# A change to a kernel

A Trainium2 kernel in raw Bass. Each change is traced through the code before it is run; then its result is given, and at the end why.

## The inputs

From the reference program:

~~~python
D_MODEL = 1024
BATCH = 1
SEQ = 256
DEPTH = 2
GRID_W = 64
CTX_LEN = 256
N_EVEN = (DEPTH + 1) // 2
N_ODD = DEPTH // 2
N_MOD = 6
FNET_GROUPS = 4
FNET_GROUP_DIM = 128
FNET_WIDTH = FNET_GROUPS * FNET_GROUP_DIM
NA_HEADS = 8
NA_HEAD_DIM = 64
NA_WIDTH = NA_HEADS * NA_HEAD_DIM
NA_KH_MAX = 8
NA_KW = 16
EVEN_IN_WIDTH = FNET_WIDTH + 3 * NA_WIDTH
EVEN_MIX_WIDTH = FNET_WIDTH + NA_WIDTH
GQA_Q_HEADS = 12
GQA_KV_HEADS = 3
GQA_HEAD_DIM = 64
GQA_Q_WIDTH = GQA_Q_HEADS * GQA_HEAD_DIM
GQA_KV_WIDTH = GQA_KV_HEADS * GQA_HEAD_DIM
Q_BLOCK = 128
ROPE_THETA = 10000.0
S5_GROUPS = 16
S5_GROUP_DIM = 16
S5_WIDTH = S5_GROUPS * S5_GROUP_DIM
S5_STATE = 64
S5_DT_MIN = 0.001
S5_DT_MAX = 0.1
ODD_IN_WIDTH = GQA_Q_WIDTH + 2 * GQA_KV_WIDTH + S5_WIDTH
ODD_MIX_WIDTH = GQA_Q_WIDTH + S5_WIDTH
D_FF_DENSE = 2816
N_EXPERTS = 8
TOP_K = 2
D_FF_EXPERT = 3584
EPS = 1e-6
NEG_INF = -1e30
kernel_name = 'hybrid_fourier_natten_gqa_s5_moe_dit'
~~~

The reference program's inputs, by name, type and shape:

~~~text
x: float32 [1, 256, 1024]
c: float32 [1, 1024]
ctx: float32 [1, 256, 1024]
c_ctx: float32 [1024]
ev_mod_w: float32 [1, 1024, 6144]
ev_mod_b: float32 [1, 6144]
ev_norm_mix: float32 [1, 1024]
ev_norm_ffn: float32 [1, 1024]
ev_w_in: float32 [1, 1024, 2048]
ev_q_gain: float32 [1, 64]
ev_k_gain: float32 [1, 64]
ev_rpb: float32 [1, 8, 15, 31]
ev_w_out: float32 [1, 1024, 1024]
ev_ffn_w1: float32 [1, 1024, 2816]
ev_ffn_w3: float32 [1, 1024, 2816]
ev_ffn_w2: float32 [1, 2816, 1024]
od_mod_w: float32 [1, 1024, 6144]
od_mod_b: float32 [1, 6144]
od_norm_mix: float32 [1, 1024]
od_norm_ffn: float32 [1, 1024]
od_w_in: float32 [1, 1024, 1408]
od_q_gain: float32 [1, 64]
od_k_gain: float32 [1, 64]
od_s5_a_re: float32 [1, 2, 16, 64]
od_s5_a_im: float32 [1, 2, 16, 64]
od_s5_log_step: float32 [1, 2, 16]
od_s5_b_re: float32 [1, 2, 16, 64, 16]
od_s5_b_im: float32 [1, 2, 16, 64, 16]
od_s5_c_re: float32 [1, 2, 16, 16, 64]
od_s5_c_im: float32 [1, 2, 16, 16, 64]
od_s5_d: float32 [1, 256]
od_s5_glu_w: float32 [1, 256, 256]
od_s5_glu_b: float32 [1, 256]
od_w_out: float32 [1, 1024, 1024]
od_router_w: float32 [1, 1024, 8]
od_router_b: float32 [1, 8]
od_exp_w1: float32 [1, 8, 1024, 3584]
od_exp_w3: float32 [1, 8, 1024, 3584]
od_exp_w2: float32 [1, 8, 3584, 1024]
~~~

## The kernel

This version passes the check below. Parts that the changes do not touch are left out, as marked.

~~~python
from contextlib import ExitStack
import numpy as np
import concourse.bass as bass
from concourse import mybir
F32 = mybir.dt.float32
F32R = mybir.dt.float32r
I32 = mybir.dt.int32
ALU = mybir.AluOpType
ACT = mybir.ActivationFunctionType
AX = mybir.AxisListType.X
P = 128
D = 1024
# ... lines 13 to 31 left out
FG = [6, 6, 6, 4]
# ... lines 33 to 61 left out
RES_FFN = 8 * len(FG)
C_ID, C_REV, C_TRI, C_ONE, C_IOTA, C_MASK, C_COS, C_SIN = 0, 128, 256, 384, 512, 640, 704, 832
# ... lines 64 to 107 left out
def build(nc, a, out):
    ctx = ExitStack()
    with ctx:
# ... lines 111 to 114 left out
        bank = [ctx.enter_context(nc.psum_tensor(f"bank{i}", [P, 512], F32)) for i in range(8)]
# ... lines 116 to 162 left out
        ident = cst[:, C_ID:C_ID + P]
# ... lines 164 to 259 left out
        qk_turned, qk_act, qk_dve = sem("qk_turned"), sem("qk_act"), sem("qk_dve")
# ... lines 261 to 269 left out
        gate_psum, gate_ready = sem("gate_psum"), sem("gate_ready")
        res_psum, res_gated, res_done = sem("res_psum"), sem("res_gated"), sem("res_done")
# ... lines 272 to 280 left out
        pad_ready, lag_psum, lag_ready, we_turned, we_act, we_dve, u_turned, ut_act, ut_dve = (
            sem("pad_ready"), sem("lag_psum"), sem("lag_ready"), sem("we_turned"), sem("we_act"), sem("we_dve"),
            sem("u_turned"), sem("ut_act"), sem("ut_dve"))
        u_act, u_dve = sem("u_act"), sem("u_dve")
        s5_e, s5_e_used, s5_prev, s5_y, y_turned, y5s_ready = (
            sem("s5_e"), sem("s5_e_used"), sem("s5_prev"), sem("s5_y"), sem("y_turned"), sem("y5s_ready"))
# ... lines 287 to 344 left out
        NORMS = [(0, M_SH1, M_SC1, 4, 0), (0, M_SH2, M_SC2, 4, 8),
                 (1, M_SH1, M_SC1, 4, 8 + RES_FFN), (1, M_SH2, M_SC2, 2, 12 + RES_FFN)]
# ... lines 347 to 378 left out
        def _(sp):
# ... lines 380 to 409 left out
                else:
                    load(S_FFN + j, a["ffn_down"][2 * what[1] + what[2]], FG[what[1]] // 2 * 512)
            for n in range(3):
                load(S_IN_O + n, a["od_in"][n], IN_COLS[n][1] * DC // 2)
            sp.wait_ge(unit_done, F_UNITS)
            for i in range(2):
                sp.wait_ge(prod_saved[i], 16 * PAIRS)
            sp.dma_start(W_ET, scr_wet).then_inc(wet_landed, 16)
            sp.dma_start(W_O, scr_wo).then_inc(wo_landed, 16)
            sp.wait_ge(rot_saved, 16)
            sp.dma_start(S[:, 4608:6656], scr_rot).then_inc(rot_landed, 16)
            load(S_IN_O + 3, a["od_in"][3], IN_COLS[3][1] * DC // 2)
            sp.wait_ge(in_copied, 12)
            for s in range(2):
                sp.dma_start(scr_u[SEQ * s:SEQ * s + SEQ, :].rearrange("(t p) c -> p t c", p=P),
                             un[:, 2 - 2 * s:4 - 2 * s, :]).then_inc(u_saved, 16)
            sp.wait_ge(u_saved, 32)
            sp.dma_start(U, scr_u.rearrange("(a b) c -> a b c", b=CHUNK)).then_inc(u_landed, 16)
            sp.wait_ge(lag_ready, 1)
            sp.dma_start(scr_lag, lag.rearrange("p h m -> p (h m)")).then_inc(lag_saved, 16)
            sp.wait_ge(lag_saved, 16)
            for b in range(CHUNK):
                src = bass.AP(scr_lag.tensor, (CHUNK - 1 - b) * S5_DIM,
                              [[480, S5_DIM], [240, 2], [480 * S5_DIM, 8], [1, CHUNK * S5_DIM]])
                sp.dma_start(s5T[16 * b:16 * b + 16, :].rearrange("p (h x m) -> p h x m", h=2, x=8),
                             src).then_inc(t_landed, 16)
            for n in range(2):
                load(S_OUT_O + n, a["od_out"][n])
            def expert_half(e, n, u, wait):
                h = (2 * S_MOE + u) % HALVES
                if wait:
                    sp.wait_ge(unit_done, F_UNITS + E_UNITS * n + u - HALVES + 1)
                    sp.sem_inc(halves_reused, 1)
                sp.dma_start(ring[:, h, :], a["experts"][bass.ds(e, 1), u]
                             .rearrange("o p n -> p (o n)")).then_inc(half_landed[h], 16)
            def expert_weights(rnd):
                for u in range(HALVES):
                    if rnd == 0:
                        sp.wait_ge(*read(S_MOE - RING + u // 2))
                    expert_half(0, NE * rnd, u, rnd > 0)
                with sp.Fori(0, NE - 1) as e:
                    for u in range(HALVES, E_UNITS):
                        expert_half(e, e + NE * rnd, u, True)
                    for u in range(HALVES):
                        expert_half(e + 1, e + 1 + NE * rnd, u, True)
                for u in range(HALVES, E_UNITS):
                    expert_half(NE - 1, NE - 1 + NE * rnd, u, True)
            expert_weights(0)
            sp.wait_ge(flag_ready, 1)
            crowded = sp.value_load(flag[0:1, 0:1], min_val=0, max_val=1)
            with sp.If(crowded > 0):
                expert_weights(1)
                sp.wait_ge(final_ready, 8)
            for k in range(2 * LAT_TILES):
                h, t = divmod(k, 2)
                sp.wait_ge(final_ready, k + 1)
                sp.dma_start(out[0, t * P:(t + 1) * P, h * 512:(h + 1) * 512],
                             X[:, t, h * 512:(h + 1) * 512]).then_inc(out_done, 16)
            sp.wait_ge(out_done, 16 * 2 * LAT_TILES)
        @block.tensor
        def _(pe):
            def modulation(s):
                wait_slot(pe, S_MOD[s])
                g = [s < hi for _, hi in MOD_GROUPS].index(True)
                lo, hi = MOD_GROUPS[g]
                o = mod_bank(g)
                at = 30 - 2 * (s - lo)
                w = slot(S_MOD[s]).rearrange("p (k n) -> p k n", k=DC)
                for i in range(2):
                    for j in range(4):
                        c = 4 * i + j
                        mm = pe.matmul(o[32 * j:32 * j + 32, :], silc[:, c, at:at + 32], w[:, c, :],
                                       start=(s == lo and i == 0), stop=(s == hi - 1 and i == 1))
                mm.then_inc(mod_psum, 1)
            def modulation_turn(g):
                pe.wait_ge(mod_row, g + 1)
                lo, hi = MOD_GROUPS[g]
                n = 2 * (hi - lo)
                o, at = mod_turn_bank(g)
                for j in range(4):
# ... lines 490 to 495 stand in the diff
                for c in range(DC):
                    k = DC * q + c
                    if k >= 4:
                        pe.wait_ge(ht_act if k % 2 == 0 else ht_dve, k // 2 - 1)
                    for t in range(tiles):
                        mm = pe.transpose(bank[k % 4 + (4 if q < 2 else 0)][:, t * P:(t + 1) * P], XN(q, t)[:, c * P:(c + 1) * P], ident)
                    mm.then_inc(xn_turned, 1)
            def wait_ht(q):
                pe.wait_ge(ht_act, DC // 2 * (q + 1))
                pe.wait_ge(ht_dve, DC // 2 * (q + 1))
            def w_in_even():
                for c in range(DC):
                    if (0, c) in UNDER_IN:
                        modulation(UNDER_IN[0, c])
                    if c % 4 == 0:
                        pe.wait_ge(win_lo, c // 4 + 1)
                    pe.wait_ge(h0_lo, c + 1)
                    w = [v.rearrange("p (k n) -> p k n", k=4)[:, c % 4, :] for v in in_half(c // 4)[2:4]]
                    for t in range(TILES):
                        h = [v[c][:, t * P:(t + 1) * P] for v in (h0r, h0l)]
                        for y, (i, k) in enumerate(PASSES):
                            mm = pe.matmul(bank[IN_BANK[t]][:, :], h[i], w[k], start=(c == 0 and y == 0),
                                           stop=(c == DC - 1 and y == 2))
                        if c == DC - 1:
                            mm.then_inc(in_psum, 1)
                    if c == 3:
                        mm.then_inc(win_used, 1)
                for j in range(4, 16):
                    n, t = divmod(j, 4)
                    if j == 12:
                        modulation_turn(1)
                    pe.wait_ge(*((in_copied, j - 3) if j < 8 else (in_normed, j - 7)))
                    for c in range(DC):
                        x = 2 * n + c // 4
                        if (j, c) in UNDER_IN:
                            modulation(UNDER_IN[j, c])
                        if t == 0 and c % 4 == 0:
                            pe.wait_ge(win_lo, x + 1)
                        w = [v.rearrange("p (k n) -> p k n", k=4)[:, c % 4, :] for v in in_half(x)[2:4]]
                        h = [v[c][:, t * P:(t + 1) * P] for v in (h0r, h0l)]
                        for y, (i, k) in enumerate(PASSES):
                            mm = pe.matmul(bank[IN_BANK[j % 4]][:, :], h[i], w[k], start=(c == 0 and y == 0),
                                           stop=(c == DC - 1 and y == 2))
                        if t == 3 and c % 4 == 3 and c < DC - 1:
                            mm.then_inc(win_used, 1)
                    mm.then_inc(in_psum, 1)
            def qk_turn_even():
                for j in range(8):
                    n, c = divmod(j, 4)
                    if j in UNDER_TURN:
                        modulation(UNDER_TURN[j])
                    if c == 0:
                        pe.wait_ge(in_normed, 4 * (n + 1))
                    if j >= 2:
                        pe.wait_ge(qk_act if j % 2 == 0 else qk_dve, j // 2)
                    for t in range(TILES):
                        mm = pe.transpose(bank[j % 2][:, t * P:(t + 1) * P],
                                          hn[:, 1 + n, t, c * P:(c + 1) * P], ident)
                    mm.then_inc(qk_turned, 1)
            def fourier():
                pe.wait_ge(in_copied, 8)
                pe.wait_ge(in_normed, 8)
                pe.wait_ge(dft_landed, 16)
                for u in range(9):
                    if u in UNDER_FOUR:
                        modulation(UNDER_FOUR[u])
                    if u < 8:
                        s, g = divmod(u, 4)
                        if u >= 2:
                            pe.wait_ge(four_t, u - 1)
                        for k in range(2):
                            mm = pe.matmul(bank[4 + u % 2][:, 0:2 * HALF_F], hn[:, 0, 2 * s + k, g * P:(g + 1) * P],
                                           dft[:, 2 * HALF_F * k:2 * HALF_F * (k + 1)], start=(k == 0), stop=(k == 1))
                        mm.then_inc(four_a, 1)
                    if u >= 1:
                        v = u - 1
                        pe.wait_ge(four_t, v + 1)
                        if v >= 2:
                            pe.wait_ge(four_o, v - 1)
                        for k in range(2):
# ... lines 576 to 579 left out
            def attention(steps, j0):
                n = len(steps)
                for r in range(n + 2):
# ... lines 583 to 596 left out
                    if 1 <= r <= n:
                        for h in range(2):
# ... lines 599 to 602 left out
                            for c in range(steps[r - 1][2] // P):
                                mm = pe.transpose(bank[3 + i % 2][:, c * P:(c + 1) * P],
                                                  prob[:, i % 3, c * P:(c + 1) * P], ident)
# ... lines 606 to 622 left out
            def gate_row(q, x):
# ... lines 624 to 626 left out
                if k >= 1:
                    pe.wait_ge(gate_ready, k)
                else:
                    pe.wait_ge(four_o, 8)
                for j in range(4):
                    c = m + 4 * half + j
                    mm = pe.matmul(bank[7][:, j * P:(j + 1) * P], mod[layer][:, c, s:s + 1].to_broadcast([P, P]), ident,
                                   start=True, stop=True)
                mm.then_inc(gate_psum, 1)
            def w_out(slot0, tiles, oTv, r0, gate):
                for b in range(2 * tiles):
                    t, half = divmod(b, 2)
                    if t == 0:
                        wait_slot(pe, slot0 + half)
                    w = slot(slot0 + half).rearrange("p (k n) -> p k n", k=DC)
                    if slot0 == S_OUT_E and b == 3:
                        pe.wait_ge(mod_ready, 1)
                    if b >= 4:
                        pe.wait_ge(res_gated, r0 + b - 3)
                    for c in range(DC):
                        mm = pe.matmul(bank[3 + b % 4][:, :], oTv[:, c, t * P:(t + 1) * P],
                                       w[:, c, :], start=(c == 0), stop=(c == DC - 1))
                    mm.then_inc(res_psum, 1)
                    if b < tiles and gate == 0:
                        gate_row(gate, b)
                    if b == 0 and gate == 2:
                        gate_row(3, 1)
            def dense_swiglu(r0):
                for u, what in enumerate(F_ORDER):
                    pe.wait_ge(split_lo, u + 1)
                    if what[0] == "up":
                        n, m = what[1:]
                        w = [part(i, 2 * S_FFN + u).rearrange("p (k n) -> p k n", k=DC) for i in range(2)]
                        if n:
                            pe.wait_ge(up_silu if m == 0 else g_full, 2 * n)
                        if n in (6 // 2, 12 // 2, 18 // 2):
                            pe.wait_ge(res_gated, r0 + 8 * (n // 3) - 2 + 2 * m)
                        if u == 0:
                            for c in range(DC):
                                pe.wait_ge(ht_lo, c + 1)
                                for f in range(2):
                                    for x, (i, j) in enumerate(PASSES):
                                        mm = pe.matmul(bank[f][:, :], w[i][:, c, f * P:(f + 1) * P],
                                                       hTr[:, j, c, :], start=(c == 0 and x == 0),
                                                       stop=(c == DC - 1 and x == 2))
                        for f in range(2) if u else ():
                            for c in range(DC):
                                for x, (i, j) in enumerate(PASSES):
                                    mm = pe.matmul(bank[2 * m + f][:, :], w[i][:, c, f * P:(f + 1) * P],
                                                   hTr[:, j, c, :], start=(c == 0 and x == 0),
                                                   stop=(c == DC - 1 and x == 2))
                    else:
                        q, d, kh = what[1:]
                        k0, ks = sum(FG[:q]), FG[q] // 2
                        w = [part(i, 2 * S_FFN + u, ks * 512).rearrange("p (k n) -> p k n", k=ks) for i in range(2)]
                        if d == 1:
                            if kh == 1:
                                continue
                            pe.wait_ge(split_lo, u + 2)
                            pe.wait_ge(g_full, k0 + FG[q])
                            both = [[part(i, 2 * S_FFN + u + x, ks * 512).rearrange("p (k n) -> p k n", k=ks)
                                     for x in range(2)] for i in range(2)]
                            for t in range(TILES):
                                for c in range(FG[q]):
                                    for x, (i, j) in enumerate(PASSES):
                                        mm = pe.matmul(bank[t][:, :], gTr[:, i, c, t * P:(t + 1) * P],
                                                       both[j][c // ks][:, c % ks, :],
                                                       start=(c == 0 and x == 0), stop=(c == FG[q] - 1 and x == 2))
                                mm.then_inc(*((down_tile, 1) if t < TILES - 1 else (unit_done, 2)))
                            continue
                        if kh == 0:
                            pe.wait_ge(*((res_gated, r0 + 8 * q - 4) if q else (gate_ready, 8)))
                        for k in range(ks):
                            c = ks * kh + k
                            pe.wait_ge(g_lo, k0 + c + 1)
                            for t in range(TILES):
                                for x, (i, j) in enumerate(PASSES):
                                    mm = pe.matmul(bank[t + 4][:, :], gTr[:, i, c, t * P:(t + 1) * P], w[j][:, k, :],
                                                   start=(c == 0 and x == 0), stop=(c == FG[q] - 1 and x == 2))
                    mm.then_inc(unit_done, 1)
                    if u < 4:
                        gate_row(1, u)
            pe.wait_ge(cond_ready, 1)
            pe.wait_ge(cst_landed, 16)
            for s in range(4):
                modulation(s)
# ... lines 713 to 718 stand in the diff
            pe.wait_ge(qk_act, 4)
            pe.wait_ge(qk_dve, 4)
            attention(EVEN_STEPS, 0)
# ... lines 722 to 727 stand in the diff
                wait_ht(2)
                for i, (n, t) in enumerate(IN_JOBS):
                    if t == 0:
                        wait_slot(pe, S_IN_O + n)
                    if i >= 4:
                        pe.wait_ge(*((in_copied, i + 5) if i < 8 else (in_normed, i + 1)))
                    w_ = IN_COLS[n][1]
                    h = 2 * ((S_IN_O + n) % RING)
                    w = ring[:, h:h + 2, 0:DC // 2 * w_].rearrange("p h (k n) -> p h k n", n=w_)
                    for c in range(DC):
                        mm = pe.matmul(bank[4 + i % 4][:, 0:w_], hT[:, c, t * P:(t + 1) * P], w[:, c // 4, c % 4, :],
                                       start=(c == 0), stop=(c == DC - 1))
                    mm.then_inc(in_psum, 1)
                    s5_between(i)
            def turn_odd():
                pe.wait_ge(lag_ready, 1)
                pe.wait_ge(s5_e_used, 2)
                for jj in range(6):
                    j = 8 + jj
# ... lines 747 to 752 stand in the diff
                        o = bank[j % 2][:, t * P:(t + 1) * P]
                        if jj < 3:
                            mm = pe.transpose(o, qn[:, t % 2, (2 * jj + t // 2) * P:(2 * jj + t // 2 + 1) * P], ident)
                        else:
                            mm = pe.transpose(o, kn[:, t, jj - 3, :, :].rearrange("p b d -> p (b d)"), ident)
                    mm.then_inc(qk_turned, 1)
            def turn_inputs(ks):
                if ks[0] == 0:
                    pe.wait_ge(wet_landed, 16)
                for k in ks:
                    if k >= 2:
                        pe.wait_ge(we_dve if k % 2 == 0 else we_act, k // 2)
                    for x in range(4):
                        mm = pe.transpose(bank[2 + k % 2][:, x * P:(x + 1) * P], w_et(2 * k + x // 2, x % 2), ident)
                    mm.then_inc(we_turned, 1)
            def turn_chunks():
                for g in range(S5_GROUPS):
                    if g % 8 == 0:
                        pe.wait_ge(u_act if g == 0 else u_dve, 1)
                    mm = pe.transpose(bank[g // 8][:, 64 * (g % 8):64 * (g % 8) + 64], U2[:, g, :], ident[0:64, 0:64])
                    if g % 8 == 7:
                        mm.then_inc(u_turned, 1)
            def lags():
                pe.wait_ge(s5_e_used, 1)
                pe.wait_ge(pad_ready, 1)
                pe.wait_ge(wo_landed, 16)
                for j in range(PAIRS):
                    o = bank[0][32 * (j % 4):32 * (j % 4) + 32, 240 * (j // 4):240 * (j // 4) + 240]
                    f, r = j, PAIRS + j
                    every = slice(0, P)
                    pe.matmul(o[:, 0:128], pad[:, 0, r, :], w_o(r, 0, 1, every), start=True, stop=False)
                    pe.matmul(o[:, 0:128], pad[:, 1, r, :], w_o(r, 1, 1, every), start=False, stop=False)
                    pe.matmul(o[:, 112:128], pad[:, 0, f, :], w_o(f, 0, 0, every)[:, 0:16], start=False, stop=False)
                    pe.matmul(o[:, 128:240], pad[:, 0, f, :], w_o(f, 0, 0, every)[:, 16:128], start=False, stop=False)
                    mm = pe.matmul(o[:, 112:240], pad[:, 1, f, :], w_o(f, 1, 0, every), start=False, stop=True)
                mm.then_inc(lag_psum, 1)
            def s5_local(d):
                if d == 0:
                    pe.wait_ge(ut_act, 2)
                    pe.wait_ge(ut_dve, 2)
                for j in range(PAIRS):
                    for i in range(2):
                        for c in range(2):
                            mm = pe.matmul(bank[2 * d + c][64 * i:64 * i + 64, 64 * j:64 * j + 64],
                                           W_E[:, PAIRS * d + j, c, 64 * i:64 * i + 64], UT[d][:, 2 * j + i, :],
                                           start=True, stop=True)
                mm.then_inc(s5_e, 1)
            def s5_between(i):
                if 3 <= i < 6:
                    turn_inputs((range(0, 4), range(4, 6), range(6, 8))[i - 3])
                if i == 6:
                    pe.wait_ge(we_act, 4)
                    pe.wait_ge(we_dve, 4)
                    turn_chunks()
                if i == 7:
                    s5_local(0)
                if i == 8:
                    s5_local(1)
                if i == 9:
                    lags()
            def s5_out(q):
                if q == 0:
                    pe.wait_ge(t_landed, 16 * CHUNK)
                    pe.wait_ge(s5_prev, 2)
                half = slice(64 * (q % 2), 64 * (q % 2) + 64)
                for x in range(5):
                    for j in range(4):
                        g = 4 * j + q
                        o = bank[6 + q % 2][32 * j:32 * j + 32, 128 * (q // 2):128 * (q // 2) + 128]
                        if x == 0:
                            mm = pe.matmul(o, UT[0][:, g, 32:64], s5T[:, 128 * g:128 * g + 128], start=True, stop=False)
                        else:
                            d, c = divmod(x - 1, 2)
                            u = PAIRS * d + g // 2
                            mm = pe.matmul(o, Sp[half, c, u, :], w_o(u, c, 1 - d, half), start=False, stop=(x == 4))
                if q == 3:
                    mm.then_inc(s5_y, 1)
            def s5_turn():
                pe.wait_ge(y5_gelu, 1)
                for b in range(CHUNK):
                    for h in range(2):
                        mm = pe.matmul(bank[7][64 * h:64 * h + 64, 64 * b:64 * b + 64],
                                       gel[:, 64 * b:64 * b + 64],
                                       ident.rearrange("p (l h a) -> p l h a", l=2, h=2)[:, :, h, :],
                                       start=True, stop=True)
                mm.then_inc(y_turned, 1)
            def glu():
                pe.wait_ge(glu_landed, 16)
                pe.wait_ge(y5s_ready, 1)
                for m in range(2):
                    for k in range(2):
                        mm = pe.matmul(bank[6][:, m * SEQ:(m + 1) * SEQ], gluw[:, k, m * P:(m + 1) * P], y5s[:, k, :],
                                       start=(k == 0), stop=(k == 1))
                mm.then_inc(glu_psum, 1)
            def s5_step(r):
                if 7 <= r < 9:
                    s5_out(2 * r - 14)
                    s5_out(2 * r - 13)
                if r == 9:
                    s5_turn()
                if r == 10:
# ... lines 854 to 861 stand in the diff
            pe.wait_ge(in_copied, 16)
            attention(ODD_STEPS, ATTN_E)
# ... lines 864 to 869 stand in the diff
                for c in range(DC):
# ... lines 871 to 876 stand in the diff
            both = s5v[:, R_SEL:R_CUM + 1, :]
            for o, n, parts in ((0, 8, [(tri, sel, 0)]), (8, 8, [(one, sel, 0), (tri, sel, 1)]),
                                (16, 16, [(one, both, 0), (one, both, 1)])):
                for k, (m, x, t) in enumerate(parts):
                    mm = pe.matmul(bank[3][:, o:o + n], m, x[:, :, 8 * t:8 * t + 8], start=(k == 0),
# ... lines 882 to 888 stand in the diff
                    for c in range(DC):
                        for k, x in enumerate((xn_hi[:, t, c * P:(c + 1) * P], xn_lo[t][:, c, :])):
                            mm = pe.matmul(bank[c][:, :], x, place[:, t, :], start=(t == 0 and k == 0),
                                           stop=(t == 1 and k == 1))
                        if t == 1:
                            mm.then_inc(xt_psum, 1)
            def turn_hidden(n, m):
                pe.wait_ge(e_gated, 2 + W13_SLOTS * n + m + 1)
                pe.wait_ge(heT_lo, W13_SLOTS * n + m + 1)
                for j in range(2):
                    mm = pe.transpose(bank[2 + m % 2][:, j * P:(j + 1) * P], he[:, m % 2, j * P:(j + 1) * P], ident)
                mm.then_inc(e_turned, 1)
            def expert(e, rnd):
                n = e + NE * rnd
                g = F_UNITS + E_UNITS * n
                pe.wait_ge(xe_lo, n + 1)
                for u in range(E_UNITS):
                    pe.wait_ge(split_lo, g + u + 1)
                    w = [part(i, 2 * S_MOE + u) for i in range(2)]
                    if u < 2 * W13_SLOTS:
                        m, kh = divmod(u, 2)
                        if kh == 0:
                            pe.wait_ge(e_gated, W13_SLOTS * n + m + 1)
                        for k in range(4):
                            for x, (i, j) in enumerate(PASSES):
                                mm = pe.matmul(bank[m % 2][:, :], xer[:, i, 4 * kh + k, :],
                                               w[j][:, 512 * k:512 * k + 512],
                                               start=(kh == 0 and k == 0 and x == 0),
                                               stop=(kh == 1 and k == 3 and x == 2))
                        mm.then_inc(unit_done, 1)
                        if kh == 1 and m >= 1:
                            turn_hidden(n, m - 1)
                    else:
                        v = u - 2 * W13_SLOTS
                        pe.wait_ge(heT_lo, 2 + W13_SLOTS * n + v + 1)
                        for k in range(2):
                            c = 2 * v + k
                            for h in range(2):
                                for x, (i, j) in enumerate(PASSES):
                                    mm = pe.matmul(bank[4 + h][:, :], heTr[:, i, c, :],
                                                   w[j][:, D * k + 512 * h:D * k + 512 * h + 512],
                                                   start=(c == 0 and x == 0), stop=(c == EC - 1 and x == 2))
                        mm.then_inc(unit_done, 1)
                        if v == 0:
                            turn_hidden(n, W13_SLOTS - 1)
                    if u in SCATTER_AT:
                        scatter(n + rnd, SCATTER_AT.index(u))
            def scatter(i, h):
                if h == 0:
                    pe.wait_ge(gte_ready, i + 1)
                pe.wait_ge(y_lo, 2 * i + h + 1)
                for t in range(2):
                    k = 2 * h + t
                    pe.wait_ge(e_added, 4 * i + k + 2)
                    for j in range(2):
                        mm = pe.matmul(bank[6 + k % 2][:, :], gTe[:, t * P:(t + 1) * P],
                                       yer[:, j, h * 512:(h + 1) * 512], start=(j == 0), stop=(j == 1))
                    mm.then_inc(e_scatter, 1)
            def experts(rnd):
                if rnd == 0:
                    place_tokens()
                pe.wait_ge(pick_ready, rnd + 1)
                for g in range(4):
                    if rnd == 0:
                        pe.wait_ge((xt_act, xt_dve)[g % 2], g // 2 + 1)
                    for j in range(2):
                        for t in range(2):
                            mm = pe.transpose(bank[g][:, (2 * j + t) * P:(2 * j + t + 1) * P],
                                              pick[:, t, 2 * g + j, :], ident)
                    mm.then_inc(pick_turned, 1)
                pe.wait_ge(gta_act, 2 * (rnd + 1))
                pe.wait_ge(gta_dve, 2 * (rnd + 1))
                with pe.Fori(0, NE) as e:
                    expert(e, rnd)
                for h in range(2):
                    scatter(NE + (NE + 1) * rnd, h)
            experts(0)
            pe.wait_ge(flag_ready, 1)
            crowded = pe.value_load(flag[0:1, 0:1], min_val=0, max_val=1)
            with pe.If(crowded > 0):
                experts(1)
        @block.scalar
        def _(act):
# ... lines 972 to 1019 left out
            def split_in(x):
                h, w, hi, _ = in_half(x)
# ... lines 1022 to 1118 left out
            def gate_row(q, x):
                s, half = divmod(x, 2)
                k = 2 * sum(GATES[i][2] for i in range(q)) + x
                if 0 < q < 3 and x == 0:
                    act.wait_ge(res_gated, [0, 8, 8 + RES_FFN][q])
# ... lines 1124 to 1129 left out
                act.activation(g[:, half * 512:(half + 1) * 512], bank[7][:, :], ACT.Copy).then_inc(gate_ready, 1)
# ... lines 1131 to 1287 left out
        def _(dve):
# ... lines 1289 to 1350 left out
            def gated_sum(half_tiles, r0, banks, buf, gate, wait):
                for k, (half, t) in enumerate(half_tiles):
                    r = r0 + k
                    dve.wait_ge(gate_ready, wait + (2 * (t // 2) + half + 1 if buf is tmp else 0))
                    if buf is tmp:
                        dve.wait_ge(res_psum, (r if r < 8 else r - RES_FFN) + 1)
                    if r >= 2:
                        dve.wait_ge(res_done, r - 1)
                    dve.tensor_tensor(buf[:, r % 2, :], bank[banks[k]][:, :],
                                      gate[:, t // 2, half * 512:(half + 1) * 512], ALU.mult).then_inc(res_gated, 1)
# ... lines 1361 to 1374 left out
            def split_in(x):
                _, w, hi, lo = in_half(x)
# ... lines 1377 to 1408 left out
            for j in range(1, 8, 2):
                dve.wait_ge(qk_turned, j + 1)
                dve.tensor_scalar(hT[:, j, :], bank[1][:, :], vec[:, V_HCOL + j // 4:V_HCOL + j // 4 + 1], None,
                                  ALU.mult).then_inc(qk_dve, 1)
# ... lines 1413 to 1423 left out
            def attention(steps, j0, oTv, c0):
                n = len(steps)
                for r in range(n + 2):
                    if r < n:
                        keys, _, p, s, t = steps[r][2:7]
# ... lines 1429 to 1510 left out
            def s5_piece(d, x):
# ... lines 1512 to 1517 left out
                if x == 0:
# ... lines 1519 to 1525 left out
                    dve.sem_inc(s5_e_used, 1)
# ... lines 1527 to 1547 left out
            def s5_between(i):
# ... lines 1549 to 1566 left out
                if i == 10:
# ... lines 1568 to 1575 left out
                    dve.sem_inc(lag_ready, 1)
# ... lines 1577 to 1592 left out
            for j in range(9, 14, 2):
                dve.wait_ge(qk_turned, j + 1)
                jj = j - 8
                dve.tensor_copy(HT[:, 512 * jj:512 * jj + 512], bank[1][:, :]).then_inc(qk_dve, 1)
# ... lines 1597 to 1609 left out
            gated_sum(halves2[:1], 8 + RES_FFN, [3], tmp, G, 8)
            split_unit(0, 0)
            gated_sum(halves2[1:2], 9 + RES_FFN, [4], tmp, G, 8)
            split_unit(0, 1)
            gated_sum(halves2[2:3], 10 + RES_FFN, [5], tmp, G, 8)
            normed_tile(3, 0)
            gated_sum(halves2[3:], 11 + RES_FFN, [6], tmp, G, 8)
# ... lines 1617 to 1787 left out
        def _(pool):
# ... lines 1789 to 1793 left out
            def residual(half_tiles, r0, buf):
                for k, (half, t) in enumerate(half_tiles):
                    r = r0 + k
                    pool.wait_ge(res_gated, r + 1)
# ... lines 1798 to 1841 left out
            for _ in range(8):
# ... lines 1843 to 1964 left out
            residual([(half, t) for t in range(2) for half in range(2)], 8 + RES_FFN, tmp)
# ... lines 1966 to 2038 left out
    arrays.update(ev_mod=strips(f["ev_mod_w"][0]), ev_in=strips(f["ev_w_in"][0]), od_mod=strips(f["od_mod_w"][0]),
                  ev_out=strips(f["ev_w_out"][0]), od_out=strips(f["od_w_out"][0]),
                  od_in=slots(f["od_w_in"][0], IN_COLS))
# ... lines 2042 to 2066 left out
~~~

## The check

Each version is built for the chip and then run in the instruction-level simulator with its race detector on. The run must end, and the outputs must be finite and agree with the reference within bounds. A version can fail by a data race, a semaphore race, a deadlock, NaN or inf, wrong values, a read of memory that it has not written, or a refusal by the build. The simulator fills memory that was never written with NaN and refuses most reads of bytes that still belong to an earlier tile.

## Change 1, to the kernel above

~~~diff
--- before.py
+++ after.py
@@ -490,6 +490,9 @@
                     mm = pe.matmul(o[:, at + n * j:at + n * j + n], mod_rows(g)[:, j * P:(j + 1) * P], fold[:, 0:n],
                                    start=True, stop=True)
                 mm.then_inc(mod_turned, 1)
+            def keep_busy(n):
+                for _ in range(n):
+                    pe.matmul(bank[7][:, 0:P], ident, ident, start=True, stop=True)
             def norm_turn(q):
                 tiles = NORMS[q][3]
                 pe.wait_ge(xn_ready, sum(NORMS[i][3] for i in range(q + 1)))
@@ -713,6 +716,7 @@
                 if s == 1:
                     norm_turn(0)
             modulation_turn(0)
+            keep_busy(18)
             w_in_even()
             qk_turn_even()
             fourier()
@@ -722,6 +726,8 @@
             pe.wait_ge(o_ready, len(EVEN_STEPS))
             pe.wait_ge(four_o, 8)
             w_out(S_OUT_E, 4, oT, 0, 0)
+            pe.wait_ge(gate_ready, 2)
+            keep_busy(15)
             norm_turn(1)
             dense_swiglu(8)
             def w_in_odd():
@@ -747,6 +753,7 @@
                     if jj == 0:
                         pe.wait_ge(head_ready, 4)
                     if jj == 3:
+                        keep_busy(4)
                         pe.wait_ge(head_ready, 8)
                     pe.wait_ge(qk_act if j % 2 == 0 else qk_dve, j // 2)
                     for t in range(4):
@@ -854,8 +861,11 @@
                     glu()
                 if 10 <= r < 13:
                     gate_row(2 + r // 12, r % 2)
+            pe.wait_ge(gate_ready, 8)
+            keep_busy(17)
             norm_turn(2)
             w_in_odd()
+            keep_busy(9)
             turn_odd()
             pe.wait_ge(qk_act, 7)
             pe.wait_ge(qk_dve, 7)
@@ -864,6 +874,8 @@
             pe.wait_ge(ssm_ready, 1)
             pe.wait_ge(o_ready, len(EVEN_STEPS) + len(ODD_STEPS))
             w_out(S_OUT_O, 2, oTo, 8 + RES_FFN, 2)
+            pe.wait_ge(gate_ready, 12)
+            keep_busy(15)
             norm_turn(3)
             wait_ht(3)
             for t in range(2):
@@ -871,6 +883,7 @@
                     mm = pe.matmul(bank[2][:, 8 * t:8 * t + 8], hT[:, c, t * P:(t + 1) * P],
                                    vec[:, V_RW + 8 * c:V_RW + 8 * c + 8], start=(c == 0), stop=(c == DC - 1))
             mm.then_inc(logits, 1)
+            keep_busy(8)
             pe.wait_ge(sel_ready, 1)
             tri, one = cst[:, C_TRI:C_TRI + P], cst[:, C_ONE:C_ONE + P]
             sel = s5v[:, R_SEL:R_SEL + 1, :]
@@ -882,7 +895,7 @@
                                    stop=(k == len(parts) - 1))
             mm.then_inc(ranks, 1)
             def place_tokens():
-                pe.wait_ge(gate_ready, 12)
+                keep_busy(7)
                 pe.wait_ge(xn_los, 2)
                 for t in range(2):
                     pe.wait_ge(place_ready, t + 1)
~~~

### Trace

1. The diff, in order.
 - New helper `keep_busy(n)`: n matmuls of `ident` by `ident` into `bank[7][:, 0:P]`, each `start=True`, with no wait and no increment.
 - `keep_busy(18)` after `modulation_turn(0)`.
 - After the even `w_out`: a wait `gate_ready` >= 2, then 15 matmuls.
 - In `turn_odd` at `jj == 3`: 4 matmuls before the `head_ready` wait.
 - Before `norm_turn(2)`: a wait `gate_ready` >= 8, then 17 matmuls. After `w_in_odd()`: 9 matmuls with no wait.
 - After the odd `w_out`: a wait `gate_ready` >= 12, then 15 matmuls.
 - After `logits`: 8 matmuls.
 - In `place_tokens`: the wait `gate_ready` >= 12 is replaced by 7 matmuls.

2. Legality of the helper. The operands are `ident`, a [128,128] fp32 slice of `cst`, on both sides. The output is 128 fp32 columns, which is 512 bytes of one 2 KiB bank. PE has already waited for `cst_landed` >= 16 before the first call, so the constant is written. The shapes are legal and `nc.tensor` is the right engine. What remains is who still needs bank 7 at each call.

3. `keep_busy(18)`. `norm_turn(0)` writes banks `k % 4 + 4`, so bank 7 takes k=3 and k=7. At k=7 PE waits `ht_dve` >= 2, which frees the k=3 contents. The k=7 contents are freed by the fourth `ht_dve` increment. Between that transpose and the filler stand modulations 2 and 3 and the `mod_row` wait of `modulation_turn(0)`. The engine that increments `mod_row`, and what precedes it there, is in left-out lines. This place stays undecided.

4. Even `w_out(S_OUT_E, 4, oT, 0, 0)`. The line `if b < tiles and gate == 0: gate_row(gate, b)` runs for b = 0, 1, 2, 3. That makes four gate rows in bank 7. In each, PE writes all 512 columns and increments `gate_psum`. ACT then runs `act.activation(g[...], bank[7][:, :], ACT.Copy).then_inc(gate_ready, 1)`.
 - Row 0 waits `four_o` >= 8.
 - Row 1 waits `gate_ready` >= 1.
 - Row 2 waits `gate_ready` >= 2.
 - Row 3 waits `gate_ready` >= 3.
 The copy of row 3 raises `gate_ready` to 4.

5. Question: does the new `pe.wait_ge(gate_ready, 2)` hold the filler until row 3 has been copied? PE already passed `gate_ready` >= 3 in row 3, so a wait for 2 is met at once and adds nothing. Only the value 4 would show that bank 7 is free.
 The totals agree with this count. `dense_swiglu` issues four more rows and waits for 8. Rows (2,0), (2,1), (3,0) and (3,1) bring 12. The two other new waits use exactly those totals, 8 and 12.

6. Question: does something else between row 3 and the filler order ACT's fourth copy? Trips b = 4 to 7 wait `res_gated` >= `r0 + b - 3`, which is 1, 2, 3, 4. PE's order is (t, half) = (0,0), (0,1), (1,0), (1,1), and so on. The first four gated sums therefore belong to tiles 0 and 1. `gated_sum` on `tmp` waits `gate_ready` for `2 * (t // 2) + half + 1`, which is 1 or 2 for these tiles. Tiles 2 and 3 need 3 and 4, but only gated sums 5 to 8 reach those. By these waits `res_gated` >= 4 implies `gate_ready` >= 2 and no more. `wait_slot` occurs only at t == 0, and `mod_ready` is waited before the matmuls of b=3, ahead of row 3. Nothing printed orders the fourth copy.

7. Before the change, the next writer of bank 7 was `norm_turn(1)` at c=3. Its `xn_ready` wait needs all four tiles' norms, hence all gated sums, hence `gate_ready` >= 4. The filler now stands in front of that wait and writes columns 0 to 127 of bank 7, while ACT's read of columns 0 to 511 has no ordering against it. The Trainium skill's PSUM page says that a TensorE write and a ScalarE read of one bank and quadrant must be kept apart by semaphore, since the hardware raises a collision error and does not stall.

8. `keep_busy(17)` waits `gate_ready` >= 8. The eighth row is the last issued by then, so the gate copies are closed. The down matmuls use banks 4 to 7 for d == 0. The later down group with d == 1 uses banks 0 to 3, and the last d == 0 group in bank 7 has a DVE reader whose release by this point is not shown in full. No finding is taken from it.

9. `keep_busy(9)` after `w_in_odd`. Jobs write `bank[4 + i % 4]`, so i = 3, 7, 11 land in bank 7. The waits use `in_copied` 9 to 12 for i = 4 to 7 and `in_normed` from 9 for i >= 8. Four u jobs, four key/value jobs and two pairs of q jobs give twelve jobs, the last being i=11 in bank 7. Its reader is counted by a later `in_normed`, and the loop ends without a wait for it. `keep_busy(9)` is next on the PE queue. With that job list, whose table is left out, the filler overwrites 128 columns of the result right after it is produced. The `head_ready` wait in `turn_odd` comes only later.

10. Correction to step 9's weight: `IN_JOBS` is not printed, so twelve is derived from the semaphore totals. It supports the finding of step 7 and is not needed for it.

11. `keep_busy(4)` at jj=3 follows `head_ready` >= 4, with whatever bank 7 held since step 9. After the odd `w_out`, `gate_ready` >= 12 covers all twelve rows, so that filler is ordered against the gate copies. The fillers after `logits` and in `place_tokens` follow that same PE wait, and `norm_turn(3)` uses banks 0 to 3 because q >= 2. The removed wait for 12 is therefore already satisfied earlier in PE order.

12. Weighing. The filler can only spoil bank 7; it touches no semaphore, so neither deadlock nor semaphore race follows. The first clear fault is after the even `w_out`: PE writes bank 7 while ACT's fourth gate copy reads it, and the threshold 2 is two short of the four rows issued. The missing ordering holds on every schedule and is what a race detector looks for. A second likely one is the unguarded filler after `w_in_odd`. The forecast is a data race on PSUM bank 7.

Verdict before the run: it fails with a data race (chance of passing: 4 in 100).

### Result

The version failed with a data race.

~~~text
PsumBankConflict: PSUM bank conflict (core 0): PE WRITE(bank7) and the earlier DVE READ(bank7) both use PSUM bank 7, partitions 0-31, and nothing orders them: the earlier instruction is DVE instruction #357 and engine PE is only synchronized with DVE instructions through #353.
Prior Instruction I-9897 : DVE TensorTensor wait:S[res_done]>=34 out=[dt.float32@tmpf_set+512:[[1024, 128], [1, 512]]] in=[dt.float32@bank7_set:[[512, 128], [1, 512]], dt.float32@GF_set+1024:[[2048, 128], [1, 512]]] op=AluOpType.mult  update:S[res_gated]++1
Current Instruction I-4333 :  PE Matmult wait:S[gate_ready]>=8 out=[dt.float32@bank7_set:[[512, 128], [1, 128]]] in=[dt.float32@cst_set:[[1008, 128], [1, 128]], dt.float32@cst_set:[[1008, 128], [1, 128]]] start_tensor_calc=True stop_tensor_calc=True tile_size=(128, 128) tile_position=(0, 0) 
~~~

## Trying a fix

The PE line is the first matmul of `keep_busy(17)`, held only by `gate_ready` >= 8. The DVE line is a gated sum: `res_done` >= 34 is `r - 1`, so r = 35, the bank 7 tile of the last d == 0 group, and it raises `res_gated` to 36. The last `res_gated` wait of the up units is for 8 + 24 - 2 + 2 = 32; #357 is four sums later. PE must wait for 36, `4 + RES_FFN`; no gate count supplies it.

Two more places may slip. Four even gate rows bring `gate_ready` to 4, not 2 (step 5). After `w_in_odd`, job 11 likely still has a reader in bank 7 (step 9). `s5_e_used` >= 2 frees bank 2 until the odd attention, so the fillers of 9 and 4 go there, behind that wait.

~~~diff
--- before.py
+++ after.py
@@ -491,7 +491,7 @@
                                    start=True, stop=True)
                 mm.then_inc(mod_turned, 1)
-            def keep_busy(n):
+            def keep_busy(n, b=7):
                 for _ in range(n):
-                    pe.matmul(bank[7][:, 0:P], ident, ident, start=True, stop=True)
+                    pe.matmul(bank[b][:, 0:P], ident, ident, start=True, stop=True)
             def norm_turn(q):
                 tiles = NORMS[q][3]
@@ -727,5 +727,5 @@
             pe.wait_ge(four_o, 8)
             w_out(S_OUT_E, 4, oT, 0, 0)
-            pe.wait_ge(gate_ready, 2)
+            pe.wait_ge(gate_ready, 4)
             keep_busy(15)
             norm_turn(1)
@@ -749,4 +749,5 @@
                 pe.wait_ge(lag_ready, 1)
                 pe.wait_ge(s5_e_used, 2)
+                keep_busy(9, 2)
                 for jj in range(6):
                     j = 8 + jj
@@ -754,5 +755,5 @@
                         pe.wait_ge(head_ready, 4)
                     if jj == 3:
-                        keep_busy(4)
+                        keep_busy(4, 2)
                         pe.wait_ge(head_ready, 8)
                     pe.wait_ge(qk_act if j % 2 == 0 else qk_dve, j // 2)
@@ -863,8 +864,8 @@
                     gate_row(2 + r // 12, r % 2)
             pe.wait_ge(gate_ready, 8)
+            pe.wait_ge(res_gated, 4 + RES_FFN)
             keep_busy(17)
             norm_turn(2)
             w_in_odd()
-            keep_busy(9)
             turn_odd()
             pe.wait_ge(qk_act, 7)
~~~

The wait for 36 counts the very DVE read that the message names, and `norm_turn(2)` needs later sums anyway, so it adds no deadlock. Four gate copies precede the norms that `norm_turn(1)` needs, so 4 is reachable too. The main risk is bank 2: the DVE lines ahead of the one that raises `s5_e_used` are left out, and a reader of bank 2 that it does not count would be a new race. The first filler, step 3's open place, ran without a report. Chance of passing: 84 in 100.

The patched version passed the check.

The run confirms that the patched version passes, though it was not run on a chip. The wait for 36 cures the reported race. The `gate_ready` 4 and bank 2 hunks were not tested alone. That `s5_e_used` frees bank 2, and that job 11 still has a reader, rest on left-out lines. Given up: the nine matmuls no longer fill PE's waits for `lag_ready` and `s5_e_used`. `gate_ready` >= 8 there adds nothing, since `dense_swiglu` already waited for it.

## Why change 1 failed

The rule that decides the case comes from the message and from the PSUM page of the Trainium skill: a PE write and a DVE read of one bank and quadrant need an ordering, whichever columns they touch. On a chip an overlap raises a collision and can corrupt the read; not run.

In the kernel before the change `norm_turn(2)` uses banks 0 to 3. Bank 7 is next written in `w_in_odd`, behind the `xn_ready` and `wait_ht(2)` chain.

The trace in hindsight. The forecast was right, but for a wrong cause: step 7 placed the race after the even `w_out`, against ACT. Step 8 stood at the real place.

Step 8 took no finding there, although the printed lines give enough to compare the counts, since PE's `res_gated` waits end below what the last d == 0 sum in bank 7 produces.

Step 12, "The first clear fault is after the even `w_out`": that filler comes earlier in PE order, and the failing run stopped at a later one without a report on it. Step 12's "The missing ordering holds on every schedule" was therefore unsupported, and so was step 7's "has no ordering against it": step 6 had shown only that nothing printed orders the fourth copy. Any such ordering is in left-out lines, so the chip question stays open for the threshold 2. The patched version waits for 4 there.

Step 9's second fault looks real, although its job list is unprinted; no run reported it. The patched version moves that filler to another bank. Step 3 rested on left-out lines; its filler stays unchanged in the patched version, which passed.

To carry over. When filler matmuls write a PSUM bank, identify the last access to the bank by each other engine at each call, and compare the count that its completion produces with the largest count PE has already waited for. A wait on another product that once used the bank covers it only if the increment it counts is itself ordered after that access.
